# A change to a kernel

A Trainium2 kernel in Tile. Each change is traced through the code before it is run; then its result is given, and at the end why.

## The inputs

From the reference program:

~~~python
D_MODEL = 1024
BATCH = 1
SEQ = 1024
DEPTH = 1
EPS = 1e-6
CHUNK = 128
SSD_INNER = D_MODEL
SSD_HEADDIM = 64
SSD_HEADS = SSD_INNER // SSD_HEADDIM
SSD_GROUPS = 2
SSD_STATE = 128
SSD_CONV = 4
SSD_CONV_DIM = SSD_INNER + 2 * SSD_GROUPS * SSD_STATE
LRU_WIDTH = D_MODEL
LRU_BLOCKS = 4
LRU_BLOCK = LRU_WIDTH // LRU_BLOCKS
LRU_CONV = 4
LRU_C = 8.0
RET_HEADS = 4
RET_QK_DIM = D_MODEL // (2 * RET_HEADS)
RET_V_DIM = D_MODEL // RET_HEADS
RET_WIDTH = RET_HEADS * RET_V_DIM
ROPE_BASE = 10000.0
FFN_DIM = 3 * D_MODEL
FFN_CONV = 3
N_BRANCHES = 3
IN_SPLITS = (SSD_INNER, SSD_CONV_DIM, SSD_HEADS, LRU_WIDTH, LRU_WIDTH,
             RET_HEADS * RET_QK_DIM, RET_HEADS * RET_QK_DIM, RET_WIDTH, RET_WIDTH,
             N_BRANCHES * D_MODEL)
IN_PROJ_DIM = sum(IN_SPLITS)
kernel_name = 'hybrid_ssd_rglru_retention_gated_block'
~~~

The reference program's inputs, by name, type and shape:

~~~text
x: float32 [1, 1024, 1024]
norm_mix: float32 [1, 1024]
w_in: float32 [1, 1024, 10768]
ssd_conv_w: float32 [1, 4, 1536]
ssd_conv_b: float32 [1, 1536]
ssd_dt_bias: float32 [1, 16]
ssd_a_log: float32 [1, 16]
ssd_d: float32 [1, 16]
ssd_norm: float32 [1, 1024]
lru_conv_w: float32 [1, 4, 1024]
lru_conv_b: float32 [1, 1024]
lru_w_a: float32 [1, 4, 256, 256]
lru_b_a: float32 [1, 1024]
lru_w_i: float32 [1, 4, 256, 256]
lru_b_i: float32 [1, 1024]
lru_lambda: float32 [1, 1024]
w_branch: float32 [1, 3, 1024, 1024]
w_o: float32 [1, 1024, 1024]
norm_ffn: float32 [1, 1024]
ffn_w_in: float32 [1, 1024, 6144]
ffn_conv_w: float32 [1, 3, 3072]
ffn_conv_b: float32 [1, 3072]
ffn_w_out: float32 [1, 3072, 1024]
norm_final: float32 [1024]
~~~

## The kernel

This version passes the check below. Parts that the changes do not touch are left out, as marked.

~~~python
import heapq
import numpy as np
import concourse.bass as bass
import concourse.tile as tile
from concourse import mybir
F32 = mybir.dt.float32
F32R = mybir.dt.float32r
AF = mybir.ActivationFunctionType
ALU = mybir.AluOpType
PSUM = bass.MemoryType.PSUM
DRAM = bass.MemoryType.DRAM
P = 128
T = 1024
D = 1024
KT = D // P
H = 512
NF = 24
EPS = 1e-6
W = H + 4
O = 4
SLOTS = {
    "E": 8,
    "C": 12,
    "L": 4,
    "K": 2,
    "AH": 6, "AL": 6,
# ... lines 27 to 44 left out
class Plan:
# ... lines 46 to 48 left out
    def buf(self, name, tag, shape=(P, W), dt=F32):
        return Buf(name, tag, shape, dt)
    def op(self, engs, fn, r=(), w=(), prio=0.0, table=None):
        o = Op()
        o.engs, o.fn, o.prio, o.table = engs, fn, prio, table
# ... lines 54 to 83 left out
    def schedule(self, slots):
# ... lines 85 to 99 left out
        done = []
# ... lines 101 to 118 left out
        while events:
# ... lines 120 to 138 left out
            for e in engines:
# ... lines 140 to 188 left out
                dur = o.engs[e]
# ... lines 190 to 203 left out
        return sorted(ops, key=lambda o: (o.start, o.idx))
def fap(ap, n):
    return ap
class K:
# ... lines 208 to 210 left out
        self.now = 0.0
        self.nconv = 0
    def act(self, out, in_, func=AF.Copy, r=(), w=(), n=H, prio=None, scale=None, bias=None):
        kw = {}
        dur = 0.093 + 0.000833 * n
        def fn(e):
            kw = {}
            if scale is not None:
                kw["scale"] = scale() if callable(scale) else scale
# ... lines 220 to 226 stand in the diff
        engs = {"DVE": d}
        if pool and not any(b.tag in PSUMS for b in list(r) + list(w)):
            engs["POOL"] = 0.15 + 0.0021 * n
        return self.pl.op(engs, fn, r, w, self.now if prio is None else prio)
    def gps(self, fn, r, w, n=H, prio=None):
        return self.pl.op({"POOL": 0.15 + 0.0021 * n}, fn, r, w, self.now if prio is None else prio)
    def pe(self, fn, dur, r, w, prio=None):
        return self.pl.op({"PE": dur}, fn, r, w, self.now if prio is None else prio)
    def dma(self, out, in_, r, w, kb=256, prio=None):
        self.pl.op({"DMA": max(0.46, kb / 360.0)}, lambda e: e.dma_start(out(), in_()), r, w,
                   self.now if prio is None else prio)
    def E(self, name, tag="E"):
        return self.pl.buf(name, tag)
    def R(self, name, tag, n=H):
        return self.pl.buf(name, tag, (P, n), F32R)
    def PS(self, name, tag="pc"):
        return self.pl.buf(name, tag, (P, H))
    def dram(self, name):
        b = self.pl.buf(name, None)
        b.t = self.dpool.tile([P, H], F32, name=name)
        return b
    def store(self, d, src, prio=None):
        self.dma(lambda: d.t, lambda: src.t[:, O:], [src], [d], prio=prio)
    def load(self, name, tag, d, prio=None):
        b = self.E(name, tag)
        self.dma(lambda: b.t[:, O:], lambda: d.t, [d], [b], prio=prio)
        return b
    def load_in(self, name, tag, ap, prio=None):
        b = self.E(name, tag)
        n = 1
        for s in ap.shape[1:]:
            n *= s
# ... lines 259 to 265 stand in the diff
        lead, step = self.SETS[name][1:3]
        def get(p, half, t, pr, again=False):
            key = p + 4 * half, t
            if not callable(raws):
                return raws[key[0]][t]
            if again or key not in raw:
                raw[key] = raws(*key, pr)
            return raw[key]
        def split(key, p, b, pr):
# ... lines 275 to 286 left out
        for m, key in enumerate(self.OPS):
            for n, p in enumerate(order):
                pr = t - lead + step * m + 0.6 * n
                x = lambda half, tok, again=False: get(p, half, tok, pr - self.RAW, again)
                if key == "T1":
                    t1 = sub(key, p, x(0, 1), x(0, 0), pr)
                    a, b = x(0, 0), x(1, 1)
                    self.vec(lambda e, a=a, b=b, t1=t1: e.tensor_tensor(
                        a.t[:, O:], b.t[:, O:], t1.t, ALU.subtract), [b, t1], [a], prio=pr)
                elif key == "T2":
                    split(key, p, x(0, 0), pr)
                elif key == "T3":
                    sub(key, p, x(1, 1), x(0, 1), pr)
                elif key == "T4":
                    sub(key, p, x(1, 0, True), x(0, 0), pr)
# ... lines 302 to 311 stand in the diff
            q.raw, q.sums, q.A, q.ps, q.e, q.done = {}, {}, {}, {}, {}, set()
        def load(q, t, strips):
            for s in strips:
                b = q.k.pl.buf(f"wr{s}_{q.name}{len(q.done)}", "WR", (P, KT * P))
                q.k.dma(lambda b=b: b.t, lambda s=s: q.src[:, s * KT * P : (s + 1) * KT * P], [], [b], kb=512,
                        prio=t - q.k.STRIP + 0.1 * s)
                q.raw[s] = b
            q.sums, q.A = {}, {}
        def block(q, key):
            b, h = q.raw[int(key[1]) - 1], int(key[2]) - 1
            return b, (lambda: b.t[:, h * H : (h + 1) * H])
        SUMS = {"S1": ("A21", "A22", ALU.add), "S2": ("S1", "A11", ALU.subtract),
                "S3": ("A11", "A21", ALU.subtract), "S4": ("A12", "S2", ALU.subtract)}
        def operand(q, key, t):
            if key[0] == "A":
                return q.block(key)
            if key not in q.sums:
# ... lines 329 to 336 left out
                q.k.vec(lambda e: e.tensor_tensor(s.t, aap(), bap(), op), [a, b], [s], prio=t - 1.0)
                q.sums[key] = (s, lambda: s.t)
            return q.sums[key]
        def prep(q, prods, t, step):
            for n, j in enumerate(prods):
                key = q.k.PROD[j][0]
                pr = t + n * step - q.k.PREP
                b, ap = q.operand(key, pr)
                h = q.k.R(f"{q.name}{key}h", "AH")
                l = q.k.R(f"{q.name}{key}l", "AL")
                q.k.act(lambda h=h: h.t, ap, r=[b], w=[h], prio=pr)
# ... lines 348 to 361 stand in the diff
                ps = q.ps[bank]
                ah, al = q.A[j]
                for m, p in enumerate(q.order):
                    bh, bl = q.bset[bop, p]
                    def fn(e, m=m, p=p, bh=bh, bl=bl, ah=ah, al=al, ps=ps, start=start):
                        c = slice(p * P, (p + 1) * P)
                        kw = dict(skip_group_check=True)
# ... lines 369 to 396 stand in the diff
        mid = [j for j in self.ALL if j not in first and j not in late]
        prog = [(q, first, (0,)) for q in qs[:early]]
        prog += [(q, mid, (0, 1)) for q in qs[:early]]
        prog += [(q, [j for j in self.ALL if j not in late], (0, 1)) for q in qs[early:]]
        prog += [(q, late, (0, 1)) for q in qs if late]
        t = self.now
        for q, prods, strips in prog:
            step = paces[qs.index(q)] / 7
            q.load(t, strips)
            q.prep(prods, t, step)
            q.run(prods, t, step)
            t += step * len(prods)
        self.now = t
    def out_buf(self, name, buf, ap, ps, func=AF.Copy, tag="E"):
        o = self.E(f"o_{name}", tag) if ps else buf
        if ps or func != AF.Copy:
            self.act(lambda: o.t[:, O:], ap, func, r=[buf], w=[o])
        return o
    def use_func(self, dst, func=AF.Copy):
        def use(s, half, buf, ap, ps):
            d = dst(s, half)
            self.store(d, self.out_buf(d.name, buf, ap, ps, func))
        return use
    def conv(self, raw, halo, w, b, taps, name):
        cv = self.E(f"cv_{name}")
        if halo is None:
            self.vec(lambda e: e.memset(raw.t[:, O - 3 : O], 0.0), [], [raw], n=3, pool=True)
        else:
            self.vec(lambda e: e.tensor_copy(raw.t[:, O - 3 : O], halo()), [self.halo], [raw], n=3)
        self.act(lambda: cv.t[:, O:], lambda: raw.t[:, O:], AF.Identity, r=[raw], w=[cv],
                 scale=lambda: w(taps - 1), bias=b)
# ... lines 428 to 434 stand in the diff
        def use(s, half, buf, ap, ps):
            ch = chan(s)
            d = dst(s, half)
            raw = self.out_buf(d.name, buf, ap, ps)
            h0 = nq % 4 * 8 + s * 4
            hs = slice(h0, h0 + 3)
            cv = self.conv(raw, (lambda: self.halo.t[:, hs]) if half else None,
                           lambda k: w(ch, k), lambda: b(ch), taps, d.name)
            if not half:
                self.vec(lambda e: e.tensor_copy(self.halo.t[:, hs], raw.t[:, W - 3 :]), [raw], [self.halo], n=3)
            if func is not None:
                self.act(lambda: cv.t[:, O:], lambda: cv.t[:, O:], func, r=[cv], w=[cv])
            self.store(d, cv)
        return use
    def rstd(self, acc, n, name):
        ps = self.PS(f"ss_{name}")
        self.pe(lambda e: e.matmul(ps.t, self.c["ones"], acc.t[:, O:], start=True, stop=True), 0.86,
                [acc], [ps])
        self.act(lambda: acc.t[:, O:], lambda: ps.t, AF.Ln, r=[ps], w=[acc], scale=1.0 / n,
                 bias=lambda: self.c["eps"])
        self.act(lambda: acc.t[:, O:], lambda: acc.t[:, O:], AF.Exp, r=[acc], w=[acc], scale=-0.5)
    def sum_sq(self, ps, sqs, first, last):
        def fn(e):
            for n, sq in enumerate(sqs):
                for s in range(4):
                    e.matmul(ps.t[:, s : s + 1], sq.t[:, O + s * P : O + (s + 1) * P], self.c["ones"][:, :1],
                             start=first and n == 0 and s == 0, stop=last and n == len(sqs) - 1, skip_group_check=True)
        self.pe(fn, 0.86 * len(sqs), sqs, [ps])
    def rstd_ps(self, ps, n, tmp):
        r = lambda: tmp.t[:, O : O + 4]
        self.act(r, lambda: ps.t[:, :4], AF.Sqrt, r=[ps], w=[tmp], n=4, scale=1.0 / n,
                 bias=lambda: self.c["eps"])
        self.vec(lambda e: e.reciprocal(r(), r()), [tmp], [tmp], dur=0.1)
        self.pe(lambda e: [e.matmul(ps.t[:, s * P : (s + 1) * P], tmp.t[:, O + s, None].to_broadcast([P, P]),
                                    self.c["ident"], start=True, stop=True) for s in range(4)], 0.87, [tmp], [ps])
        return ps
    def add_sq(self, acc, b, name, tag="L", tmp=None, pool=True):
        if acc.writer is None:
            self.act(lambda: acc.t[:, O:], lambda: b.t[:, O:], AF.Square, r=[b], w=[acc])
        else:
            sq = tmp or self.E(f"sq_{name}", tag)
            self.act(lambda: sq.t[:, O:], lambda: b.t[:, O:], AF.Square, r=[b], w=[sq])
            self.vec(lambda e: e.tensor_tensor(acc.t[:, O:], acc.t[:, O:], sq.t[:, O:], ALU.add),
                     [acc, sq], [acc], pool=pool)
# ... lines 479 to 485 stand in the diff
        op = 0.07 + 0.00105 * n
        def absx(e_):
            e, s, s2 = tmp()
            v.scalar_tensor_tensor(e, x(), -1.0, x(), ALU.mult, ALU.max)
        def head(e_):
            e, s, s2 = tmp()
            v.tensor_scalar(s, e, 2.0, None, ALU.add)
            v.reciprocal(s, s)
            v.tensor_tensor(s, s, e, ALU.mult)
            v.tensor_tensor(s2, s, s, ALU.mult)
            v.tensor_scalar(e, s2, 1.0 / 19, None, ALU.mult)
        def steps(ds):
            def fn(e_):
# ... lines 499 to 502 left out
        def tail(e_):
# ... lines 504 to 541 left out
        self.Bdt = self.fixed("dt_", None)
        self.Bcc = self.fixed("cc_", None)
        self.Bcar = self.fixed("car_", None)
    def fixed(self, name, t):
        b = self.pl.buf(name, None)
# ... lines 547 to 549 left out
    def start(self):
        pl, c = self.pl, self.c
        x = [[None, None] for _ in range(KT)]
        acc = [self.E(f"acc_mix{t}", "K") for t in range(2)]
        self.now = -100.0
        wdt = pl.buf("wdt", "L", (P, KT * 16))
        self.dma(lambda: wdt.t, lambda: self.i["w_dt"], [], [wdt], kb=64)
# ... lines 557 to 562 stand in the diff
            for k in range(KT):
                self.now = self.START[0] + self.START[1] * t + 0.7 * k
                x[k][t] = self.load_in(f"x{k}_{t}", "C" if k % 4 < 3 else "E",
                                       self.i["xT"][k][:, t * H : (t + 1) * H])
                self.add_sq(acc[t], x[k][t], f"x{k}_{t}")
                self.pe(lambda e, k=k, t=t, pdt=pdt: e.matmul(
                    pdt.t[:16, :], wdt.t[:, k * 16 : k * 16 + 16], x[k][t].t[:, O:],
                    start=(k == 0), stop=(k == KT - 1)), 1.7 if 4 * t + k < 3 else 0.86, [wdt, x[k][t]], [pdt])
            ps = self.PS(f"ss_mix{t}")
            self.now = -100.0 + self.START[2] * t
            self.sum_sq(ps, [acc[t]], True, True)
# ... lines 574 to 583 left out
        self.now = self.TDT
# ... lines 585 to 590 left out
        tmp = self.E("sp_tmp", "L")
# ... lines 592 to 597 left out
        ch = lambda ap: ap.rearrange("p (c h) -> p c h", h=16)
# ... lines 599 to 622 left out
        pr = self.PS("ps_acs")
        self.pe(lambda e: [e.transpose(pr.t[:, s * P : (s + 1) * P], tm.t[:, s * P : (s + 1) * P].bitcast(F32),
                                       c["ident"]) for s in range(4)], 0.4, [tm], [pr])
        self.Brow = self.R("acs_row", "HL")
# ... lines 627 to 636 left out
        acc = [self.E(f"acc_ssd{t}", "K") for t in range(2)]
# ... lines 638 to 666 left out
    def ssd_pair(self, j, t, g, cm, btm, cbt, car, pd, zd, yd, acc, now):
# ... lines 668 to 671 left out
        self.now = now
# ... lines 673 to 676 left out
        xs = self.load(f"xs{nm}", "L", pd["xs", j, t])
# ... lines 678 to 680 left out
        xdt, xds = self.E(f"xdt{nm}", "C"), self.E(f"xds{nm}", "C")
# ... lines 682 to 687 left out
        pss = self.PS(f"ps_st{nm}")
        self.pe(lambda e: [e.matmul(pss.t[:, s * P : (s + 1) * P], at(btm, s), at(xds, s), start=True, stop=True)
                           for s in range(ns)], 0.22 * ns, [btm, xds], [pss])
        sv = self.E(f"sv{nm}", "C")
        carap = lambda: car.t[:, O + co : O + co + P]
        if t == 0:
            self.vec(lambda e: e.tensor_copy(at(sv, 1), pss.t[:, :P]), [pss], [sv], n=P)
        else:
            self.act(lambda: at(sv, 0), carap, r=[car], w=[sv], n=P)
        for s in range(1 if t == 0 else 0, ns):
            for hh in range(2):
                q = slice(hh * 64, hh * 64 + 64)
                last = t == 0 and s == 3
# ... lines 701 to 714 stand in the diff
            for s in range(4):
                self.act(lambda mt=mt, s=s: at(mt, s), lambda pa=pa, s=s: pa.t[:, s * P : (s + 1) * P], AF.Relu,
                         r=[pa, self.Bdt], w=[mt], n=P, scale=-1.0,
                         bias=lambda hh=hh, s=s: self.acs[:, 4 * t + s, h0 + hh, None])
            self.act(lambda mt=mt: mt.t[:, O:], lambda mt=mt: mt.t[:, O:], AF.Exp, r=[mt], w=[mt], scale=-1.0)
            self.vec(lambda e, mt=mt: e.tensor_tensor(mt.t[:, O:], mt.t[:, O:], cbt.t[:, O:], ALU.mult),
                     [mt, cbt], [mt], pool=True)
            m.append(mt)
        pso = self.PS(f"ps_of{nm}")
        s0 = 1 if t == 0 else 0
        self.pe(lambda e: [e.matmul(pso.t[:, s * P : (s + 1) * P], at(sv, s), at(cm, s), start=True, stop=True)
                           for s in range(s0, 4)], 0.22 * (4 - s0), [sv, cm], [pso])
        lo = s0 * P
        self.vec(lambda e: e.tensor_tensor(e_.t[:, O + lo :], pso.t[:, lo:], e_.t[:, O + lo :], ALU.mult),
                 [pso, e_], [e_])
        psy = self.PS(f"ps_y{nm}")
        def diag(e):
            for s in range(4):
                for hh in range(2):
# ... lines 734 to 740 stand in the diff
                 [xs, e_], [xs], pool=True)
        sz = self.load(f"sz{nm}", "L", zd[j, t])
        self.vec(lambda e: e.tensor_tensor(xs.t[:, O:], xs.t[:, O:], sz.t[:, O:], ALU.mult), [xs, sz], [xs],
                 pool=True)
        self.store(yd[j][t], xs)
        if j == 0:
            self.act(lambda: acc[t].t[:, O:], lambda: xs.t[:, O:], AF.Square, r=[xs], w=[acc[t]])
        else:
            self.act(lambda: sz.t[:, O:], lambda: xs.t[:, O:], AF.Square, r=[xs], w=[sz])
            self.vec(lambda e: e.tensor_tensor(acc[t].t[:, O:], acc[t].t[:, O:], sz.t[:, O:], ALU.add),
                     [acc[t], sz], [acc[t]], pool=True)
    def lru(self, xd, gd, yd, p0, unit):
        c = self.c
        n = 0
        for b in range(4):
            wts = []
            self.now = p0 + n * unit
            for e_ in range(2):
                j = 2 * b + e_
                raw = self.load_in(f"lw{j}", "L", self.i["w_lru"][j])
                wh, wl = self.R(f"lwh{j}", "C"), self.R(f"lwl{j}", "C")
# ... lines 762 to 765 left out
            for t in range(2):
                self.now = p0 + n * unit
                n += 1
                xb, xr = [], []
# ... lines 770 to 779 left out
    def lru_tile(self, j, t, wt, x, xr, gd, yd):
        c = self.c
        nm = f"{j}_{t}"
        wh, wl = wt
        ps = []
        for g in range(2):
            p_ = self.PS(f"ps_l{nm}{g}")
            def fn(e, g=g, p_=p_):
                for k in range(2):
                    s = slice((2 * g + k) * P, (2 * g + k + 1) * P)
                    h, l = xr[k]
# ... lines 791 to 797 stand in the diff
        self.act(lambda: tt.t[:, o], lambda: ps[0].t, AF.Sigmoid, r=[ps[0]], w=[tt],
                 bias=lambda: c["lru_b_a"][:, j : j + 1])
        self.act(lambda: ig.t[:, o], lambda: ps[1].t, AF.Sigmoid, r=[ps[1]], w=[ig],
                 bias=lambda: c["lru_b_i"][:, j : j + 1])
        self.act(lambda: q.t[:, o], lambda: tt.t[:, o], AF.Exp, r=[tt, self.Bcc], w=[q],
                 scale=lambda: self.cc[:, j : j + 1])
        self.act(lambda: tt.t[:, o], lambda: tt.t[:, o], AF.Tanh, r=[tt, self.Bcc], w=[tt],
                 scale=lambda: self.cc[:, j : j + 1])
        self.act(lambda: sq.t[:, o], lambda: q.t[:, o], AF.Square, r=[q], w=[sq])
        self.vec(lambda e: e.scalar_tensor_tensor(tt.t[:, o], sq.t[:, o], 1.0, tt.t[:, o], ALU.add, ALU.mult),
                 [sq, tt], [tt])
        self.act(lambda: tt.t[:, o], lambda: tt.t[:, o], AF.Sqrt, r=[tt], w=[tt], scale=-1.0)
        mul = lambda a, b_: self.vec(lambda e: e.tensor_tensor(a.t[:, o], a.t[:, o], b_.t[:, o], ALU.mult),
                                     [a, b_], [a], pool=True)
        mul(ig, x)
# ... lines 813 to 823 stand in the diff
    def ret(self, qd, kd, vd, sgd, yd, gl, p0, unit):
        n = 0
        for h in range(4):
            tbl = self.load_in(f"tbl{h}", "C", self.i["ret_tbl"][h])
            car = self.E(f"rcar{h}", "C")
            for t in range(2):
                self.now = p0 + n * unit
                n += 1
                self.ret_half(h, t, tbl, car, qd, kd, vd, sgd, yd, gl[h])
    def ret_half(self, h, t, tbl, car, qd, kd, vd, sgd, yd, gamma):
# ... lines 834 to 845 left out
        self.act(lambda ktm=ktm: ktm.t[:, o], lambda pt=pt: pt.t, r=[pt], w=[ktm],
                 scale=lambda h=h: c["k_dec"][:, h : h + 1])
# ... lines 848 to 852 left out
        self.vec(lambda e, sc=sc, psc=psc, tbl=tbl: e.tensor_tensor(
            c3(sc.t[:, o]), c3(psc.t), at(tbl, 0)[:, None, :].to_broadcast([P, 4, P]), ALU.mult),
            [psc, tbl], [sc])
        qx = self.E(f"qx{nm}", "C")
        self.vec(lambda e, qx=qx, q=q, tbl=tbl: e.tensor_tensor(
            c3(qx.t[:, o]), c3(q.t[:, o]), at(tbl, 1)[:, None, :].to_broadcast([P, 4, P]), ALU.mult),
            [q, tbl], [qx], pool=True)
# ... lines 860 to 868 left out
        for e_ in range(2):
# ... lines 870 to 879 left out
            for s in range(1 if t == 0 else 0, ns):
                last = t == 0 and s == 3
# ... lines 882 to 886 left out
        for e_ in range(2):
            py = self.PS(f"ps_ry{nm}{e_}")
            def fn(e, py=py, x=vt[e_], s_=st[e_], sc=sc, qx=qx, t=t):
# ... lines 890 to 899 left out
        acc = self.E(f"racc{nm}", "L")
# ... lines 901 to 903 left out
        for e_ in range(2):
            sg = self.load(f"sg{nm}{e_}", "L", sgd[2 * h + e_, t])
            for a in (acc, sg):
                self.vec(lambda e, y=ys[e_], a=a: e.tensor_tensor(
                    y.t[:, o], y.t[:, o], a.t[:, o], ALU.mult), [ys[e_], a], [ys[e_]], pool=True)
            self.store(yd[2 * h + e_][t], ys[e_])
    def record(self, gl):
        i, c = self.i, self.c
        o = slice(O, W)
        dr = self.dram
        R4 = range(4)
# ... lines 915 to 923 stand in the diff
                return pd.setdefault((kind, base + s, half), self.dram(f"{kind}{base + s}_{half}"))
            return dst
        cw = lambda ch, k: c["ssd_conv_w"][:, ch * 4 + k : ch * 4 + k + 1]
# ... lines 927 to 960 stand in the diff
        yd = [[[dr(f"yd{b}_{k}_{t}") for t in range(2)] for k in range(KT)] for b in range(3)]
        rs = self.ssd(pd, sub("z"), yd[0], tssd + self.CORE[0], self.UNIT[0])
        self.ret(sub("q"), sub("k"), sub("v"), sub("g"), yd[2], gl, tret + self.CORE[1], self.UNIT[1])
        self.lru(sub("lx"), sub("ly"), yd[1], tlru + self.CORE[2], self.UNIT[2])
        self.now = tend
        md = None
        for nb, b in enumerate((0, 2, 1)):
            self.now = now = self.now + self.SETS[f"y{b}"][0]
            def raws(k, t, pr, b=b):
                x = self.load(f"yl{b}_{k}{t}", "C", yd[b][k][t], prio=pr)
                if b == 0:
                    self.act(lambda: x.t[:, o], lambda: x.t[:, o], r=[x], w=[x], prio=pr + 3.0,
                             scale=lambda: c["ssd_norm"][:, k : k + 1])
# ... lines 974 to 976 left out
            nd = {}
            specs = []
            res = [[None, None] for _ in range(KT)]
            for j in R4:
                def use(s, half, buf, ap, ps, j=j, nb=nb, b=b, md=md, nd=nd, res=res):
                    k = j + 4 * s
                    g = self.load(f"gl{b}_{k}{half}", "L" if nb < 2 or j < 2 else "L", pd["gt", b, k, half],
                                  prio=self.now - self.XL)
                    if b == 0:
                        self.vec(lambda e: e.tensor_tensor(g.t[:, o], g.t[:, o], rs[half].t[:, o], ALU.mult),
                                 [g, rs[half]], [g], pool=True)
                    if ps:
                        out = self.E(f"m{b}_{k}{half}", self.rtag(j, 0) if nb == 2 else "E")
                    else:
                        out = buf
                    self.vec(lambda e: e.tensor_tensor(out.t[:, o], ap(), g.t[:, o], ALU.mult),
                             [buf, g], [out], pool=not ps)
                    if nb:
                        m = self.load(f"ml{b}_{k}{half}", "L", md[k, half], prio=self.now - self.XL)
                        self.vec(lambda e: e.tensor_tensor(out.t[:, o], out.t[:, o], m.t[:, o], ALU.add),
                                 [out, m], [out], pool=True)
                    if nb < 2:
                        nd[k, half] = dr(f"md{nb}_{k}{half}")
                        self.store(nd[k, half], out)
                    else:
                        res[k][half] = out
                specs.append((i["w_branch"][b, j], f"br{b}{j}", use, self.rtag(j, 0) if nb == 2 else "E"))
            self.quads(specs, bset, R4, [self.QT] * 4, self.SETS[f"y{b}"][3])
            md = nd
        now = self.now + self.SETS["mg"][0]
        bset = self.build_set(res, R4, "mg", now)
        self.now = now
        acc = [self.E(f"acc_ffn{t}", "K") for t in range(2)]
        x2 = [[None, None] for _ in range(KT)]
        xd = {}
        specs = []
        for j in R4:
            def use(s, half, buf, ap, ps, j=j):
# ... lines 1015 to 1034 stand in the diff
        fw = lambda ch, k: c["ffn_conv_w"][:, ch * 3 + k : ch * 3 + k + 1]
        fb = lambda ch: c["ffn_conv_b"][:, ch : ch + 1]
        gd = {}
        specs = []
        for f in range(NF):
# ... lines 1040 to 1046 stand in the diff
                    if not half:
                        self.vec(lambda e: e.tensor_copy(self.halo.t[:, hs], raw.t[:, W - 3 :]), [raw],
                                 [self.halo], n=3)
# ... lines 1050 to 1066 stand in the diff
                return self.load(f"gl{ch}_{k}{t}", "C", gd[8 * ch + k, t], prio=pr)
            bset = self.build_set(raws, R4, f"g{ch}", now)
            self.now = now
            nd = {}
            specs = []
# ... lines 1072 to 1081 stand in the diff
                    else:
                        self.add_sq(acc[half], out, f"e{k}{half}", tmp=x, pool=j < 2)
                        x3[k][half] = out
# ... lines 1085 to 1091 stand in the diff
            gn = lambda k: c["norm_final"][:, k : k + 1]
            shared = self.SHARED[t]
            self.now += self.FINW
            for k in shared:
                b = x3[k][t]
                self.act(lambda b=b: b.t[:, o], lambda b=b: b.t[:, o], r=[b], w=[b], scale=lambda k=k: gn(k))
# ... lines 1098 to 1100 left out
            for k in shared + [k for k in range(KT) if k not in shared]:
# ... lines 1102 to 1115 left out
    PREP, RAW, STRIP = 14.0, 3.0, 9.0
# ... lines 1117 to 1120 left out
        "y1": (-6.0, -10.0, 5.0, 3),
        "mg": (15.0, 12.5, 8.5, 9),
        "h2": (19.0, 10.0, 5.5, 2),
        "g0": (51.0, 10.0, 7.0, 3),
        "g1": (67.0, 10.0, 12.0, 7),
        "g2": (-8.0, 15.0, 4.5, 20),
# ... lines 1127 to 1135 stand in the diff
        o = slice(O, W)
        def use(s, half, buf, ap, ps):
            if half not in tabs:
                hc = slice(half * H, (half + 1) * H)
                tabs[half] = [self.load_in(f"{n}{h}{half}", "E", self.i[n][:, hc], prio=self.now - 10)
                              for n in ("cos", "sin")]
            cos, sin = tabs[half]
            b = self.out_buf(f"rot{h}{s}{half}", buf, ap, ps)
            t = self.E(f"rt{h}{s}{half}")
            for a, z in ((0, 64), (64, 0)):
                self.vec(lambda e, a=a, z=z: e.tensor_tensor(
                    t.t[a : a + 64, o], b.t[z : z + 64, o], sin.t[z : z + 64, o], ALU.mult), [b, sin], [t])
            self.vec(lambda e: e.tensor_tensor(b.t[:, o], b.t[:, o], cos.t[:, o], ALU.mult), [b, cos], [b],
                     pool=True)
            self.vec(lambda e: e.tensor_tensor(b.t[:, o], b.t[:, o], t.t[:, o], ALU.add), [b, t], [b], pool=True)
            d = pd["qk"[s], h, half] = self.dram(f"rot{'qk'[s]}{h}{half}")
            self.store(d, b)
        return use
# ... lines 1154 to 1158 left out
                tc.tile_pool(name="dram", bufs=1, space=DRAM) as dpool:
# ... lines 1160 to 1175 left out
def pairs():
    z0, xbc, dt, ly, lx, q, k, vv, rg, gt = np.cumsum([0, 1024, 1536, 16, 1024, 1024, 512, 512, 1024, 1024])
# ... lines 1178 to 1197 left out
    o["w_quads"] = strips(w, cols)
# ... lines 1199 to 1260 left out
~~~

## The check

Each version is built for the chip and then run in the instruction-level simulator with its race detector on. The run must end, and the outputs must be finite and agree with the reference within bounds. A version can fail by a data race, a semaphore race, a deadlock, NaN or inf, wrong values, a read of memory that it has not written, or a refusal by the build. The simulator fills memory that was never written with NaN and refuses most reads of bytes that still belong to an earlier tile. Tile gives a tile its slot at its first write; tiles of one tag take their slots in the order in which the code first writes them, while other ready work may be reordered; a deadlock over slots is found when the kernel is built. The race detector takes semaphore waits and drains, with what follows from them, as order. Queue order serves between TensorE's matmuls and transposes, except in the row-tile case below; on another engine it does not order a compute instruction's write after an earlier compute instruction's read, whatever the distance. It also counts as data races, when nothing orders them, two engines on one PSUM bank and 32-partition quadrant, reads included; two matmuls from different row tiles of one tiling mode into one bank and quadrant; and two Pool instructions in which different Q7 cores both read or both write the same 16 partitions, the cores being counted from each operand's start partition. A wait on an engine's compute instruction covers its earlier compute instructions. Most reads of SBUF or PSUM bytes last written under another tensor's name are refused, padding included.

## Change 1, to the kernel above

~~~diff
--- before.py
+++ after.py
@@ -220,7 +220,7 @@
             if bias is not None:
                 kw["bias"] = bias() if callable(bias) else bias
             e.activation(out(), in_(), func, **kw)
-        dur += 0.093 * ((scale is not None and callable(scale)) + (bias is not None))
+        dur += (0.093 if n > P else 0.025) * ((scale is not None and callable(scale)) + (bias is not None))
         return self.pl.op({"ACT": dur}, fn, r, w, self.now if prio is None else prio, TABLES.get(func))
     def vec(self, fn, r, w, n=H, prio=None, pool=False, fast=False, dur=None):
         d = dur if dur else 0.07 + (0.00055 if fast else 0.00105) * n
@@ -259,7 +259,7 @@
         assert n <= H
         self.dma(lambda: b.t[:, O : O + n], lambda: ap, [], [b], kb=n / 2, prio=prio)
         return b
-    OPS = ("B11", "B21", "T1", "T2", "T3", "T4", "B22")
+    OPS = ("B11", "B21", "T1", "T2", "T3", "B22", "T4")
     def build_set(self, raws, order, name, t):
         res = {}
         raw = {}
@@ -302,10 +302,10 @@
                 else:
                     split(key, p, x(int(key[1]) - 1, int(key[2]) - 1), pr)
         return res
-    QT = 84 * 0.2135
+    QT = 84 * 0.2322
     PROD = {1: ("A11", "B11", "x"), 6: ("S2", "T2", "y"), 2: ("A12", "B21", "x"), 7: ("S3", "T3", "y"),
             5: ("S1", "T1", "z"), 4: ("A22", "T4", "y"), 3: ("S4", "B22", "z")}
-    ALL = (1, 5, 6, 2, 7, 4, 3)
+    ALL = (1, 5, 6, 2, 7, 3, 4)
     class Quad:
         def __init__(q, k, src, bset, order, name, use, tag="E"):
             q.k, q.src, q.bset, q.order, q.name, q.use, q.tag = k, src, bset, order, name, use, tag
@@ -348,14 +348,18 @@
                 q.k.vec(lambda e, l=l, ap=ap, h=h: e.tensor_tensor(l.t, ap(), h.t.bitcast(F32), ALU.subtract),
                         [b, h], [l], pool=True, prio=pr)
                 q.A[j] = (h, l)
-        def comb(q, out, a, bank, pr):
-            ps = q.ps[bank]
-            q.k.vec(lambda e: e.tensor_tensor(out.t[:, O:], a.t[:, O:], ps.t, ALU.add), [a, ps], [out], prio=pr)
+        def copy(q, out, oap, a, aap, pr):
+            q.k.act(oap, aap, r=[a], w=[out], prio=pr)
         def run(q, prods, t, step):
             k = q.k
+            sb = lambda b: (lambda: b.t[:, O:])
+            pp = lambda b: (lambda: b.t)
             for n, j in enumerate(prods):
                 _, bop, bank = k.PROD[j]
                 pr, end = t + n * step, t + (n + 1) * step
+                if j == 6 and "y" not in q.ps:
+                    y = q.ps["y"] = k.PS(f"y_{q.name}", "pd")
+                    q.copy(y, pp(y), q.e[1], sb(q.e[1]), pr - 1.5)
                 start = bank not in q.ps
                 if start:
                     q.ps[bank] = k.PS(f"{bank}_{q.name}", "pd")
@@ -369,28 +373,37 @@
                         e.matmul(ps.t, ah.t[:, c], bh.t, start=(start and m == 0), stop=False, **kw)
                         e.matmul(ps.t, ah.t[:, c], bl.t, start=False, stop=False, **kw)
                         e.matmul(ps.t, al.t[:, c], bh.t, start=False, stop=(m == 3), **kw)
-                    k.pe(fn, 3 * 0.2145, [ah, al, bh, bl], [ps], prio=pr + 0.01 * m)
+                    k.pe(fn, 3 * 0.2322, [ah, al, bh, bl], [ps], prio=pr + 0.01 * m)
                 q.done.add(j)
                 k.now = end
-                sb = lambda j: (lambda b=q.e[j]: b.t[:, O:])
-                if j in (1, 6, 7):
-                    o = q.e[{1: 1, 6: 2, 7: 3}[j]] = k.E(f"e{j}_{q.name}", q.tag)
                 if j == 1:
-                    k.act(lambda o=o: o.t[:, O:], lambda ps=ps: ps.t, r=[ps], w=[o], prio=end)
+                    if 6 in prods:
+                        y = q.ps["y"] = k.PS(f"y_{q.name}", "pd")
+                        q.copy(y, pp(y), ps, pp(ps), end)
+                    else:
+                        e1 = q.e[1] = k.E(f"e1_{q.name}")
+                        q.copy(e1, sb(e1), ps, pp(ps), end)
                 elif j == 2:
-                    q.use(0, 0, ps, lambda ps=ps: ps.t, True)
-                elif j in (6, 7):
-                    q.comb(o, q.e[1], "y", end)
+                    q.use(0, 0, ps, pp(ps), True)
+                elif j == 6:
+                    e2 = q.e[2] = k.E(f"e6_{q.name}", q.tag)
+                    q.copy(e2, sb(e2), ps, pp(ps), end)
+                elif j in (5, 7) and not {5, 7} <= q.done:
+                    e3 = q.e[3] = k.E(f"e{j}_{q.name}", q.tag)
+                    q.copy(e3, sb(e3), ps, pp(ps), end)
                 elif j == 4:
-                    q.comb(q.e[1], q.e[1], "y", end)
-                    q.use(1, 0, q.e[1], sb(1), False)
+                    q.use(1, 0, ps, pp(ps), True)
                 elif j == 3:
-                    q.comb(q.e[2], q.e[2], "z", end)
-                    q.use(0, 1, q.e[2], sb(2), False)
+                    e2 = q.e[2]
+                    k.vec(lambda e, e2=e2, ps=ps: e.tensor_tensor(e2.t[:, O:], e2.t[:, O:], ps.t, ALU.add),
+                          [e2, ps], [e2], prio=end)
+                    q.use(0, 1, e2, sb(e2), False)
                 if j in (5, 7) and {5, 7} <= q.done:
-                    q.comb(q.e[3], q.e[3], "z", end)
+                    e3 = q.e[3]
+                    k.vec(lambda e, e3=e3, ps=ps: e.tensor_tensor(e3.t[:, O:], e3.t[:, O:], ps.t, ALU.add),
+                          [e3, ps], [e3], prio=end)
                 if j in (4, 5, 7) and {4, 5, 7} <= q.done:
-                    q.use(1, 1, q.e[3], sb(3), False)
+                    q.use(1, 1, q.e[3], sb(q.e[3]), False)
     def quads(self, specs, bset, order, paces, early, defer=False):
         qs = [self.Quad(self, w, bset, order, name, use, tag) for w, name, use, tag in specs]
         first, late = (1, 2), (5, 3) if defer else ()
@@ -428,7 +441,7 @@
         for s in range(1, taps):
             self.vec(lambda e, s=s: e.scalar_tensor_tensor(
                 cv.t[:, O:], raw.t[:, O - s : W - s], w(taps - 1 - s), cv.t[:, O:], ALU.mult, ALU.add),
-                [raw, cv], [cv])
+                [raw, cv], [cv], dur=0.66)
         return cv
     def use_conv(self, dst, chan, w, b, taps, func, after=None):
         nq = self.nconv = self.nconv + 1
@@ -479,7 +492,7 @@
     def scale_by(self, b, g, r):
         rap = lambda: r.t if r.tag == "pc" else r.t[:, O:]
         self.vec(lambda e: e.scalar_tensor_tensor(b.t[:, O:], b.t[:, O:], g(), rap(), ALU.mult, ALU.mult),
-                 [b, r], [b])
+                 [b, r], [b], dur=0.66)
     def softplus(self, out, w, x, tmp, n):
         v = self.nc.vector
         bufs = [b for b in w]
@@ -557,6 +570,12 @@
         self.vec(lambda e: e.tensor_tensor(
             wdt.t.rearrange("p (k h) -> p k h", h=16), wdt.t.rearrange("p (k h) -> p k h", h=16),
             c["norm_mix"][:, :, None].to_broadcast([P, KT, 16]), ALU.mult), [wdt], [wdt], n=128)
+        zero = self.E("zero", "L")
+        self.vec(lambda e: e.memset(zero.t[:, :H], 0.0), [], [zero])
+        half16 = lambda n: zero.t[:, : H // 2].bitcast(mybir.dt.bfloat16)[:, :n]
+        for n in range(SLOTS["pd"]):
+            b = self.PS(f"prime{n}", "pd")
+            self.pe(lambda e, b=b: e.matmul(b.t, half16(P), half16(H), start=True, stop=True), 0.43, [zero], [b])
         dtc = []
         for t in range(2):
             pdt = self.PS(f"ps_dt{t}", "pd")
@@ -701,14 +720,14 @@
                 self.vec(lambda e, s=s, hh=hh, q=q, last=last: e.scalar_tensor_tensor(
                     (carap() if last else at(sv, s + 1))[:, q], at(sv, s)[:, q],
                     self.dec[:, 4 * t + s, h0 + hh, None], pss.t[:, s * P : (s + 1) * P][:, q],
-                    ALU.mult, ALU.add), [sv, pss, self.Bdt], [car] if last else [sv], n=64)
+                    ALU.mult, ALU.add), [sv, pss, self.Bdt], [car] if last else [sv], dur=0.19)
         e_ = self.E(f"e{nm}", "C")
         m = []
         for hh in range(2):
             pa = self.PS(f"ps_a{nm}{hh}")
             self.pe(lambda e, pa=pa, hh=hh: e.matmul(
                 pa.t, self.sel[:, 16 * t + h0 + hh, None].to_broadcast([P, P]), self.Brow.t,
-                start=True, stop=True), 0.2135, [self.Brow], [pa])
+                start=True, stop=True), 0.2322, [self.Brow], [pa])
             q = slice(hh * 64, hh * 64 + 64)
             self.act(lambda q=q, pa=pa: e_.t[q, O:], lambda q=q, pa=pa: pa.t[q, :], AF.Exp, r=[pa], w=[e_])
             mt = self.E(f"mt{nm}{hh}", "C")
@@ -734,7 +753,7 @@
                     q = O + s * P + hh * 64
                     e.matmul(psy.t[hh * 64 : hh * 64 + 64, s * P : (s + 1) * P], xdt.t[:, q : q + 64],
                              at(m[hh], s), start=True, stop=True)
-        self.pe(diag, 1.2, [xdt] + m, [psy])
+        self.pe(diag, 1.1, [xdt] + m, [psy])
         self.vec(lambda e: e.scalar_tensor_tensor(xs.t[:, O:], xs.t[:, O:], c["ssd_d"][:, j : j + 1], psy.t,
                                                   ALU.mult, ALU.add), [xs, psy], [xs])
         self.vec(lambda e: e.tensor_tensor(xs.t[:, O + lo :], xs.t[:, O + lo :], e_.t[:, O + lo :], ALU.add),
@@ -791,7 +810,7 @@
                     e.matmul(p_.t, wh.t[:, s], h.t, start=(k == 0), stop=False)
                     e.matmul(p_.t, wh.t[:, s], l.t, start=False, stop=False)
                     e.matmul(p_.t, wl.t[:, s], h.t, start=False, stop=(k == 1))
-            self.pe(fn, 6 * 0.2135, [wh, wl] + [a for b in xr for a in b], [p_])
+            self.pe(fn, 6 * 0.2322, [wh, wl] + [a for b in xr for a in b], [p_])
             ps.append(p_)
         tt, q, sq, ig = (self.E(f"{n}{nm}", g) for n, g in (("lt", "C"), ("lq", "C"), ("ls", "C"), ("li", "L")))
         o = slice(O, W)
@@ -813,11 +832,11 @@
         mul(ig, tt)
         if t == 0:
             self.vec(lambda e: e.tensor_tensor_scan(tt.t[:, o], q.t[:, o], ig.t[:, o], 0.0, ALU.mult, ALU.add),
-                     [q, ig], [tt])
+                     [q, ig], [tt], dur=1.15)
             self.vec(lambda e: e.tensor_copy(self.lcar[:, j : j + 1], tt.t[:, W - 1 :]), [tt], [self.Bcar], n=1)
         else:
             self.vec(lambda e: e.tensor_tensor_scan(tt.t[:, o], q.t[:, o], ig.t[:, o], self.lcar[:, j : j + 1],
-                                                    ALU.mult, ALU.add), [q, ig, self.Bcar], [tt])
+                                                    ALU.mult, ALU.add), [q, ig, self.Bcar], [tt], dur=1.15)
         gl = self.load(f"lg{nm}", "L", gd[j, t])
         mul(tt, gl)
         self.store(yd[j][t], tt)
@@ -915,9 +934,6 @@
         bset = self.start()
         pd = {}
         self.now = 0.0
-        wq = iter(range(100))
-        src = lambda: i["w_quads"][next(wq)]
-        F1, F2 = self.PACE
         order1 = range(4)
         def named(kind, base):
             def dst(s, half):
@@ -927,34 +943,40 @@
         cb = lambda ch: c["ssd_conv_b"][:, ch : ch + 1]
         lw = lambda ch, k: c["lru_conv_w"][:, ch * 4 + k : ch * 4 + k + 1]
         lb = lambda ch: c["lru_conv_b"][:, ch : ch + 1]
-        specs, paces, tnow = [], [], [0.0]
-        def q(name, use, pace):
-            specs.append((src(), name, use, "E"))
-            paces.append(pace)
-            tnow[0] += pace
+        uses = {}
         for j in R4:
-            q(f"z{j}", self.use_func(named("z", 2 * j), AF.Silu), F1)
-        q("B", self.use_conv(named("B", 0), lambda s: 8 + s, cw, cb, 4, AF.Silu), F1)
-        q("C", self.use_conv(named("C", 0), lambda s: 10 + s, cw, cb, 4, AF.Silu), F1)
+            uses["z", j] = self.use_func(named("z", 2 * j), AF.Silu)
+        uses["B", 0] = self.use_conv(named("B", 0), lambda s: 8 + s, cw, cb, 4, AF.Silu)
+        uses["C", 0] = self.use_conv(named("C", 0), lambda s: 10 + s, cw, cb, 4, AF.Silu)
         for j in R4:
-            q(f"xs{j}", self.use_conv(named("xs", 2 * j), lambda s, j=j: 2 * j + s, cw, cb, 4, AF.Silu), F1)
-        tssd = tnow[0]
+            uses["xs", j] = self.use_conv(named("xs", 2 * j), lambda s, j=j: 2 * j + s, cw, cb, 4, AF.Silu)
         for j in R4:
-            q(f"lx{j}", self.use_conv(named("lx", 2 * j), lambda s, j=j: 2 * j + s, lw, lb, 4, None), F2)
+            uses["lx", j] = self.use_conv(named("lx", 2 * j), lambda s, j=j: 2 * j + s, lw, lb, 4, None)
         for h in R4:
-            q(f"qk{h}", self.use_rot(pd, h), F2)
+            uses["qk", h] = self.use_rot(pd, h)
         for j in R4:
-            q(f"v{j}", self.use_func(named("v", 2 * j)), F2)
-        tret = tnow[0]
+            uses["v", j] = self.use_func(named("v", 2 * j))
         for j in R4:
-            q(f"g{j}", self.use_func(named("g", 2 * j), AF.Silu), F2)
+            uses["g", j] = self.use_func(named("g", 2 * j), AF.Silu)
         for j in R4:
-            q(f"ly{j}", self.use_func(named("ly", 2 * j), AF.Gelu_apprx_tanh), F2)
-        tlru = tnow[0]
+            uses["ly", j] = self.use_func(named("ly", 2 * j), AF.Gelu_apprx_tanh)
         for b in range(3):
             for j in R4:
-                q(f"gt{b}{j}", self.use_func(lambda s, half, b=b, j=j: pd.setdefault(
-                    ("gt", b, j + 4 * s, half), self.dram(f"gt{b}_{j + 4 * s}_{half}")), AF.Sigmoid), F2)
+                uses[f"gt{b}", j] = self.use_func(lambda s, half, b=b, j=j: pd.setdefault(
+                    ("gt", b, j + 4 * s, half), self.dram(f"gt{b}_{j + 4 * s}_{half}")), AF.Sigmoid)
+        index = {key: n for n, key in enumerate(uses)}
+        order = [(kind, j) for kind, js in self.ORDER for j in js]
+        assert sorted(order) == sorted(uses)
+        specs, paces, tend_of = [], [], {}
+        tnow = 0.0
+        for kind, j in order:
+            specs.append((i["w_quads"][index[kind, j]], f"{kind}{j}", uses[kind, j], "E"))
+            paces.append(self.PACES.get(kind, self.PACE))
+            tnow += paces[-1]
+            tend_of[kind] = tnow
+        tssd = max(tend_of[x] for x in ("z", "B", "C", "xs"))
+        tret = max(tend_of[x] for x in ("qk", "v", "g"))
+        tlru = max(tend_of[x] for x in ("lx", "ly"))
         self.quads(specs, bset, order1, paces, self.SETS["h"][3])
         tend = self.now
         sub = lambda kind: {(j, t): pd[kind, j, t] for kk, j, t in [k for k in pd if k[0] == kind]}
@@ -1015,20 +1037,22 @@
                 k = j + 4 * s
                 x = self.load_in(f"xx{k}{half}", "L", i["xT"][k][:, half * H : (half + 1) * H], prio=self.now - self.XL)
                 out = self.E(f"x2_{k}{half}", self.rtag(j, 1)) if ps else buf
-                self.vec(lambda e: e.tensor_tensor(out.t[:, o], ap(), x.t[:, o], ALU.add), [buf, x], [out],
+                self.vec(lambda e: e.tensor_tensor(x.t[:, o], ap(), x.t[:, o], ALU.add), [buf, x], [x],
                          pool=not ps)
+                self.act(lambda: out.t[:, o], lambda: x.t[:, o], r=[x], w=[out],
+                         scale=lambda: c["norm_ffn"][:, k : k + 1])
                 xd[k, half] = dr(f"xd{k}{half}")
-                self.store(xd[k, half], out)
-                self.add_sq(acc[half], out, f"f{k}{half}", tmp=x)
+                self.store(xd[k, half], x)
+                self.add_sq(acc[half], x, f"f{k}{half}", tmp=x)
                 x2[k][half] = out
             specs.append((i["w_o"][j], f"wo{j}", use, self.rtag(j, 1)))
         self.quads(specs, bset, R4, [self.QT] * 4, self.SETS["mg"][3], defer=True)
+        tail = self.now
         for t in range(2):
-            ps = self.PS(f"ss_ffn{t}")
-            self.sum_sq(ps, [acc[t]], True, True)
-            self.rstd_ps(ps, D, acc[t])
-            for k in range(KT):
-                self.scale_by(x2[k][t], lambda k=k: c["norm_ffn"][:, k : k + 1], ps)
+            self.now = tail - (self.LATE[0] if t == 0 else 0.0)
+            self.rstd(acc[t], D, f"ffn{t}")
+        rf = acc
+        self.now = tail
         now = self.now + self.SETS["h2"][0]
         bset = self.build_set(x2, R4, "h2", now)
         self.now = now
@@ -1040,7 +1064,9 @@
             cvs = {}
             def use(s, half, buf, ap, ps, f=f, cvs=cvs):
                 if s == 0:
-                    raw = self.out_buf(f"fa{f}{half}", buf, ap, ps)
+                    raw = self.E(f"o_fa{f}{half}") if ps else buf
+                    self.vec(lambda e: e.tensor_tensor(raw.t[:, o], ap(), rf[half].t[:, o], ALU.mult),
+                             [buf, rf[half]], [raw], pool=not ps)
                     hs = slice(f % 4 * 8, f % 4 * 8 + 3)
                     cv = self.conv(raw, (lambda: self.halo.t[:, hs]) if half else None,
                                    lambda k: fw(f, k), lambda: fb(f), 3, f"fa{f}{half}")
@@ -1050,17 +1076,21 @@
                     self.act(lambda: cv.t[:, o], lambda: cv.t[:, o], AF.Gelu_apprx_tanh, r=[cv], w=[cv])
                     cvs[half] = (cv, cv)
                 else:
-                    cvs[half, 1] = buf
+                    cvs[half, 1] = self.out_buf(f"fu{f}{half}", buf, ap, ps)
                 if half in cvs and (half, 1) in cvs:
                     a, u = cvs[half][0], cvs[half, 1]
                     self.vec(lambda e: e.tensor_tensor(a.t[:, o], a.t[:, o], u.t[:, o], ALU.mult), [a, u], [a],
                              pool=True)
+                    if f >= 2 * KT:
+                        self.vec(lambda e: e.tensor_tensor(a.t[:, o], a.t[:, o], rf[half].t[:, o], ALU.mult),
+                                 [a, rf[half]], [a], pool=True)
                     gd[f, half] = dr(f"g{f}{half}")
                     self.store(gd[f, half], a)
             specs.append((i["ffn_in"][f], f"ff{f}", use, "E"))
         self.quads(specs, bset, R4, [self.QT] * NF, self.SETS["h2"][3])
         acc = [self.E(f"acc_fin{t}", "K") for t in range(2)]
         x3 = [[None, None] for _ in range(KT)]
+        x1 = xd
         for ch in range(3):
             now = self.now + self.SETS[f"g{ch}"][0]
             def raws(k, t, pr, ch=ch):
@@ -1072,10 +1102,19 @@
             for j in R4:
                 def use(s, half, buf, ap, ps, j=j, ch=ch, xd=xd, nd=nd):
                     k = j + 4 * s
+                    if ch == 0:
+                        nd[k, half] = dr(f"xe{ch}{k}{half}")
+                        self.store(nd[k, half], self.out_buf(f"fo{k}{half}", buf, ap, ps))
+                        return
                     x = self.load(f"xl{ch}_{k}{half}", "L", xd[k, half], prio=self.now - self.XL)
                     out = self.E(f"x3_{ch}{k}{half}", self.rtag(j, 2) if ch == 2 else "E") if ps else buf
                     self.vec(lambda e: e.tensor_tensor(out.t[:, o], ap(), x.t[:, o], ALU.add), [buf, x], [out],
                              pool=not ps)
+                    if ch == 1:
+                        y = self.load(f"xr{k}{half}", "L", x1[k, half], prio=self.now - self.XL)
+                        for a, op in ((rf[half], ALU.mult), (y, ALU.add)):
+                            self.vec(lambda e, a=a, op=op: e.tensor_tensor(
+                                out.t[:, o], out.t[:, o], a.t[:, o], op), [out, a], [out], pool=True)
                     if ch < 2:
                         nd[k, half] = dr(f"xe{ch}{k}{half}")
                         self.store(nd[k, half], out)
@@ -1085,7 +1124,9 @@
                 specs.append((i["ffn_out"][ch, j], f"fo{ch}{j}", use, self.rtag(j, 2) if ch == 2 else "E"))
             self.quads(specs, bset, R4, [self.QT] * 4, self.SETS[f"g{ch}"][3], defer=ch == 2)
             xd = nd
+        tail = self.now
         for t in range(2):
+            self.now = tail - (self.LATE[1] if t == 0 else 0.0)
             ps = self.PS(f"ss_fin{t}")
             self.sum_sq(ps, [acc[t]], True, True)
             self.rstd_ps(ps, D, acc[t])
@@ -1127,9 +1168,13 @@
     }
     START = (-93.0, 43.0, 49.0, 9.0, -13.0)
     XL = 9.0
+    LATE = (0.0, 0.0)
     CORE = (20.0, -65.0, 20.0)
     TDT = 66.0
-    PACE = (22.5, 25.0)
+    PACE, PACES = 25.0, dict(z=22.5, B=22.5, C=22.5, xs=22.5)
+    A4 = (0, 1, 2, 3)
+    ORDER = (("z", A4), ("B", (0,)), ("C", (0,)), ("xs", A4), ("lx", A4), ("qk", A4), ("v", A4), ("g", A4),
+             ("ly", A4), ("gt0", A4), ("gt1", A4), ("gt2", A4))
     UNIT = (18.0, 22.0, 25.0)
     def use_rot(self, pd, h):
         tabs = {}
~~~

### Trace

1. Inventory, in diff order.
 - `act` costs: `dur` only.
 - `OPS`, `ALL`: T4 after B22, product 4 after 3.
 - `QT` and the PE times: cost only.
 - `comb` becomes `copy`. `run` seeds PSUM bank "y" (tag `pd`) by an ACT copy of P1. e1 remains only where 6 is not in the same run, with tag E.
 - `conv`, `scale_by`, scan, state and `diag`: durations only.
 - `start`: `zero` (tag L), one bf16 `prime{n}` matmul per `pd` slot.
 - `record`: a `uses` dict, `ORDER`, `PACES`.
 - `wo` use: the residual goes in x, and `out` = x * norm_ffn. The `ffn{t}` norm becomes `rstd` into acc, kept as `rf` (tag K).
 - FFN: the a half is multiplied by rf before its conv; rf is applied to u at f>=16, or after chunk 1.
 - `ffn_out`: chunk 0 is stored raw, chunk 1 scales and adds `x1`.
 - `LATE`: priorities.

2. Algebra of a plain quad, ALL = 1,5,6,2,7,3,4.
 - j=1: x=P1 with start; `q.copy(y, pp(y), ps, pp(ps), end)` gives y=P1.
 - j=5: z=P5 with start; `j in (5,7) and not {5,7} <= q.done` gives e3=P5.
 - j=6: "y" is in `q.ps`, so start=False; y=P1+P6, and e2 is its copy.
 - j=2: x=P1+P2, used as (0,0).
 - j=7: y=P1+P6+P7. The `not` branch is false and the later `if` adds y to e3, giving P1+P5+P6+P7.
 - j=3: z=P5+P3; e2 becomes P1+P6+P5+P3.
 - j=4: y=P1+P6+P7+P4, used as (1,0); then e3 as (1,1).
 The old code summed the same four results, so each output matches.

3. Early and deferred runs. An early quad runs (1,2): 6 is absent, so e1=P1 goes to SBUF. In the second run `if j == 6 and "y" not in q.ps` copies e1 into y before the matmul. `q.load` resets raw, sums and A, but neither `q.ps` nor `q.e`. With defer, j=7 finds 5 not done, so e3 copies y=P1+P6+P7. Late j=5 starts z and adds P5, and {4,5,7} then uses e3. Late j=3 accumulates z=P5+P3 into e2. The sums hold here as well.

4. Does a matmul without start add to the ACT seed? The Trainium skill's PSUM page says that ACT writes do not change written-bits, and that a matmul without `first_mm` adds where the bit is set and overwrites where it is clear. So every bank that y takes must have its bits set on 128 partitions and 512 columns. Product matmuls write all of `ps.t`: `start=(start and m == 0)` clears the bank and sets every bit in the same instruction. After any x, z or y tile the bank is fully set. The one bank state still to settle is the first use.

5. First use. `for n in range(SLOTS["pd"])` issues one full [128,512] matmul per slot with start=True, which sets all bits of that bank. Prime tiles have no reader, so could two share a slot? The pool's choice of free slot is not in the printed lines. Later x tiles also set banks before most y seeds. This stays a risk, not a shown fault.

6. `pdt` comes after the primes and writes `pdt.t[:16, :]` with start at k=0. That clears quadrant 0, partitions 0-31, and writes 16 of them. Would partitions 16-31 stay clear for a y seed there? By that page a write sets the bits of its columns on all 32 partitions of the quadrant, so all 512 columns are set again. Quadrants 1-3 keep the prime's bits. Closed by the per-quadrant setting. Other `pd` uses in left-out lines cannot be judged.

7. Prime operands. `zero` is memset on columns 0..511, 2048 bytes. `zero.t[:, : H // 2].bitcast(bfloat16)` covers 256 fp32 = 512 bf16; `half16(P)` takes 128 and `half16(H)` 512. Both lie inside the memset, both are bf16, and the output is one fp32 bank. The bitcast changes the element size, whereas the printed ones keep it. Whether the builder widens the last dimension is not shown; the code plainly expects it.

8. Ordering on the seed. ACT reads x and writes y, two tiles in two banks. PE's product 6 writes y, a dependency on the same tile, so Tile puts a wait there. Product 2 writes x after the ACT read of x, a tracked write-after-read. The accumulate meets bytes last written under y's own name. `skip_group_check=True` covers the missing start. No unordered pair appears.

9. Slots. Tag K has 2. acc_ffn is now live to chunk 1's `rf[half]` reads. acc_fin is first written in `add_sq`, reached only at ch==2, after those reads in code order, so no circular wait arises. A quad still has four results: outs (0,0) and (1,0), e2 and e3. In deferred sets up to four e1 tiles take E, of 8 slots, and each is freed by its seed copy. In `pd`, x, z and y are live together, three banks as before. Tag L has 4: wdt, zero and two squares at start. Full E occupancy depends on left-out scheduler lines.

10. `wo` use. x = ap + x, then `out` = x*norm, store x, then `add_sq(..., tmp=x)` squares x in place, once acc has a writer. The store and the ACT read come earlier and are tracked. For buf outputs, `out` is overwritten after the vec has read it. With PSUM input, pool is False by `pool=not ps`.

11. FFN. `rstd` multiplies ones by acc over all partitions, then Ln and Exp(-0.5): rf is a [128,512] tile of per-token factors. The a half gets rf before the conv and halo copy, so the halo values are scaled too. For f<16 the gate lacks u's rf; chunk 0 stores raw, and chunk 1 forms (fo0+fo1)*rf + x1. A per-token factor commutes with the product over channels. Chunk 2 (f>=16) is scaled before its store. `x1 = xd` is bound before `xd = nd`. All terms carry rf exactly once.

12. Do use orders keep the halo right? (0,0), (0,1), (1,0), (1,1): half 0 precedes half 1 for each s. `cvs[half, 1]` for the PSUM case now goes through `out_buf`, so the Pool product reads SBUF.

13. OPS. T4 reads x(1,0) and x(0,0) while B22 reads x(1,1), so the swap touches disjoint raws. `uses` keeps the old sequence, so `index` picks the same weights, and `nconv` counts alike. The ORDER keys match `uses`, 42 quads.

14. Weighing. No printed line gives a certain fault. The riskiest new access is the start=False matmul on the ACT-seeded y; the prime loop and the full-width product writes close it. What remains is prime tiles sharing a slot, the size-changing bitcast (refusal) and slot pressure (deadlock). The forecast is a pass.

Verdict before the run: it passes the check (chance of passing: 77 in 100).

### Result

The version passed the check.

## Why change 1 passed

A near version read memory that it had not written, or went out of bounds:

~~~text
RuntimeError: Attempt to read data for sbuf tensor halo_82 (id: 17) accessed memory that's uninitialized
~~~

From that version to this one:

~~~diff
--- before.py
+++ after.py
@@ -403,5 +403,6 @@
                     k.vec(lambda e, e3=e3, ps=ps: e.tensor_tensor(e3.t[:, O:], e3.t[:, O:], ps.t, ALU.add),
                           [e3, ps], [e3], prio=end)
-                    q.use(1, 1, e3, sb(e3), False)
+                if j in (4, 5, 7) and {4, 5, 7} <= q.done:
+                    q.use(1, 1, q.e[3], sb(q.e[3]), False)
     def quads(self, specs, bset, order, paces, early, defer=False):
         qs = [self.Quad(self, w, bset, order, name, use, tag) for w, name, use, tag in specs]
~~~

The easiest place to break was the order of the four results. A conv result of half 1 reads `self.halo.t[:, hs]`, and within a quad only the half 0 call of the same `s` writes that slice. With `ALL = (1, 5, 6, 2, 7, 3, 4)`, products 5 and 7 are both done at j=7, but `q.use(1, 0, ...)` comes at j=4. The guard `if j in (4, 5, 7) and {4, 5, 7} <= q.done` holds (1, 1) back until after (1, 0), in the same trip.

The near version called `q.use(1, 1, e3, sb(e3), False)` straight after the add under `{5, 7} <= q.done`. In quad B, the first conv quad, nq is 1, so `hs` for s=1 is columns 12 to 14, read before their write is recorded. That fits "halo_82 ... uninitialized"; quad B as the failing one is likely, since the message names no instruction. Tile orders conflicting accesses as the code issues them, so it cannot move a later write ahead of this read; that the kernel's own `schedule` also keeps a recorded read before a later recorded write is inferred, since those lines are left out. The rule comes from the message and the code.

The seeded bank y holds because the primes and the full-width product matmuls set its written-bits, and ACT writes leave them alone, as the Trainium skill's PSUM page states.

On a chip. No chip run of this version is shown, and a pass in the simulator leaves that open.

The trace in hindsight. The forecast was right. Step 12 closed the halo order, resting on steps 2 and 3, which place (1, 0) at j=4 and let (1, 1) follow {4, 5, 7}. Step 12 does not quote the guard, and its order is that of a full run; a deferred run gives (0,0), (1,0), (1,1), (0,1), with half 0 still first for each `s`. Step 14 called the seeded y the riskiest access and did not name the guard. The pass settles the bitcast refusal of step 7 and the build deadlock over slots of step 9. It shows no wrong sum from the primes of step 5, but not which slots they took. Steps 5, 6 and 9 rested partly on lines that are not printed, and step 7 on what the builder does with the bitcast.

To carry over. When products or their result calls are reordered, list the calls in every run order and check that each call that reads a carried halo comes after the call that writes the same slice; a result that is complete early may still have to wait.
